# A change to a kernel

A Trainium2 kernel in raw Bass. Each change is traced through the code before it is run; then its result is given, and at the end why.

## The inputs

From the reference program:

~~~python
D_MODEL = 1024
BATCH = 1
SEQ = 256
DEPTH = 2
DEC_BATCH = 8
DEC_SEQ = 1
PAST_LEN = 2048
PAGE_SIZE = 128
N_BRANCH = 4
BRANCH_W = D_MODEL // N_BRANCH
RWKV_N = 64
RWKV_H = BRANCH_W // RWKV_N
RWKV_W_LORA = 32
RWKV_A_LORA = 32
RWKV_G_LORA = 64
RWKV_COLS = 3 * BRANCH_W + RWKV_W_LORA + RWKV_A_LORA + RWKV_G_LORA
RWKV_GN_EPS = 64e-5
ML_DH = 64
ML_H = BRANCH_W // ML_DH
ML_CONV = 4
GLA_H = 4
GLA_DV = BRANCH_W // GLA_H
GLA_DK = GLA_DV // 2
GLA_LORA = 16
GLA_TAU = 16.0
RG_BLOCKS = 4
RG_BW = BRANCH_W // RG_BLOCKS
RG_CONV = 4
RG_C = 8.0
CHUNK = 64
D_FF = 2816
N_EXPERTS = 8
TOP_K = 2
N_DENSE = (DEPTH + 1) // 2
N_MOE = DEPTH // 2
DN_ALPHA = (2 * DEPTH) ** 0.25
DN_BETA = (8 * DEPTH) ** -0.25
LN_EPS = 1e-5
IN_SIZES = (
    RWKV_COLS,
    2 * BRANCH_W,
    BRANCH_W,
    BRANCH_W,
    ML_H,
    ML_H,
    GLA_H * GLA_DK,
    GLA_H * GLA_DK,
    BRANCH_W,
    BRANCH_W,
    GLA_LORA,
    BRANCH_W,
    BRANCH_W,
    N_BRANCH * D_MODEL,
)
~~~

The reference program's inputs, by name, type and shape:

~~~text
x_prompt: float32 [1, 256, 1024]
x_sample: float32 [8, 1, 1024]
state_rwkv_shift: float32 [2, 8, 896]
state_rwkv_S: float32 [2, 8, 4, 64, 64]
state_mlstm_conv: float32 [2, 8, 3, 512]
state_mlstm_C: float32 [2, 8, 4, 64, 64]
state_mlstm_n: float32 [2, 8, 4, 64]
state_mlstm_m: float32 [2, 8, 4]
state_gla_S: float32 [2, 8, 4, 32, 64]
state_rglru_conv: float32 [2, 8, 3, 256]
state_rglru_h: float32 [2, 8, 256]
w_in: float32 [2, 1024, 7320]
b_in: float32 [2, 7320]
rwkv_mu: float32 [2, 896]
rwkv_w0: float32 [2, 256]
rwkv_w_up: float32 [2, 32, 256]
rwkv_a0: float32 [2, 256]
rwkv_a_up: float32 [2, 32, 256]
rwkv_g_up: float32 [2, 64, 256]
rwkv_k_k: float32 [2, 256]
rwkv_k_a: float32 [2, 256]
rwkv_r_k: float32 [2, 4, 64]
rwkv_ln_w: float32 [2, 256]
rwkv_ln_b: float32 [2, 256]
mlstm_conv_w: float32 [2, 4, 512]
mlstm_conv_b: float32 [2, 512]
mlstm_norm_w: float32 [2, 256]
gla_alpha_up: float32 [2, 16, 128]
gla_alpha_b: float32 [2, 128]
gla_norm_w: float32 [2, 256]
rglru_conv_w: float32 [2, 4, 256]
rglru_conv_b: float32 [2, 256]
rglru_wa: float32 [2, 4, 64, 64]
rglru_ba: float32 [2, 256]
rglru_wx: float32 [2, 4, 64, 64]
rglru_bx: float32 [2, 256]
rglru_lambda: float32 [2, 256]
w_branch: float32 [2, 4, 256, 1024]
w_out: float32 [2, 1024, 1024]
ln1_g: float32 [2, 1024]
ln1_b: float32 [2, 1024]
ffn_wg: float32 [1, 1024, 2816]
ffn_wu: float32 [1, 1024, 2816]
ffn_wd: float32 [1, 2816, 1024]
moe_router: float32 [1, 1024, 8]
moe_router_b: float32 [1, 8]
moe_wg: float32 [1, 8, 1024, 2816]
moe_wu: float32 [1, 8, 1024, 2816]
moe_wd: float32 [1, 8, 2816, 1024]
ln2_g: float32 [2, 1024]
ln2_b: float32 [2, 1024]
~~~

## The kernel

This version passes the check below. Parts that the changes do not touch are left out, as marked.

~~~python
from contextlib import ExitStack
import numpy as np
import concourse.bass as bass
from concourse import mybir
F32 = mybir.dt.float32
F32R = mybir.dt.float32r
I32 = mybir.dt.int32
U32 = mybir.dt.uint32
ALU = mybir.AluOpType
ACT = mybir.ActivationFunctionType
AX_X = mybir.AxisListType.X
P = 128
D = 1024
KT = D // P
DEPTH = 2
TP, TD = 256, 8
T = TP + TD
FF = 2816
NE = 8
# ... lines 20 to 26 left out
NM = NU + NG
# ... lines 28 to 33 left out
FC = FF // 256
# ... lines 35 to 49 left out
    at, = (gate for gate, name in TAILS.items() if name == tail)
# ... lines 51 to 82 left out
LOW = 32
# ... lines 84 to 103 left out
def pos(item, last=False):
    return (LAST_ORDER if last else ORDER).index(item)
# ... lines 106 to 114 left out
    at = 0
# ... lines 116 to 122 left out
NPAR = _cols()
CC = {}
def _const_cols():
    at = 0
# ... lines 127 to 132 left out
NCON = _const_cols()
SCRATCH = -(-CC["bo"] // 8) * 8
# ... lines 135 to 149 left out
    row, at = s % 64, np.arange(64)[None, :]
# ... lines 151 to 166 left out
class Steps:
    def __init__(self, nc, ctx, engine, table):
        self.engine = engine
        self.first, self.count, self.sem, self.fired, self.seen = {}, {}, {}, {}, {}
        for name, n in table:
            g = self.group(name, n)
            if g not in self.sem:
                self.sem[g] = ctx.enter_context(nc.semaphore(f"{g}_{engine}"))
# ... lines 175 to 180 left out
    def step(self, name, i=0):
        if RECORD:
            self.seen[name] = self.seen.get(name, 0) + 1
            return self.scratch, 1
        g, first = self.first[name]
        assert self.fired[g] % self.count[g] == first + i, (self.engine, name, i, self.fired[g], self.count[g], first)
        self.fired[g] += 1
        return self.sem[g], 1
    def at(self, name, l, i=0):
        if RECORD:
            return self.scratch, 1
        g, first = self.first[name]
        return self.sem[g], l * self.count[g] + first + i + 1
# ... lines 194 to 234 left out
def mid(ap, n):
    return ap.unsqueeze(1).broadcast_to([ap.shape[0], n, ap.shape[1]])
def program(nc, A, O):
    with ExitStack() as ctx:
# ... lines 239 to 244 left out
        def sem(name):
            return ctx.enter_context(nc.semaphore(name))
        pe_of = Steps(nc, ctx, "pe", PE_TABLE)
        act_of = Steps(nc, ctx, "act", ACT_TABLE)
        dve_of = Steps(nc, ctx, "dve", DVE_TABLE)
        if RECORD:
            for st in (pe_of, act_of, dve_of):
                st.scratch = sem(f"rec_{st.engine}")
        act_link, dve_link, tail_link = sem("act_link"), sem("dve_link"), sem("tail_link")
        hi_done, lo_done, x_hi, x_lo = sem("hi_done"), sem("lo_done"), sem("x_hi"), sem("x_lo")
        const_in, router_in, x_in = sem("const_in"), sem("router_in"), sem("x_in")
        par_in, layer_in = sem("par_in"), sem("layer_in")
# ... lines 257 to 274 stand in the diff
        slots = sb("slots", [P, SLOTS, SLOT])
        con = sb("con", [P, NCON])
        par = sb("par", [P, NPAR])
        half = sb("half", [P, NPAR])
        lora = sb("lora", [P, 256])
        alup = sb("alup", [P, P])
        rgw = sb("rgw", [P, 4, P])
        X = sb("X", [P, KT, T])
        V8 = sb("V8", [P, KT, T])
        small = sb("small", [P, 612])
        count_i = sb("count_i", [1, 4], I32)
        SQ8 = sb("SQ8", [P, KT, T])
# ... lines 287 to 303 left out
        HEH, HEL = sb("HEH", [P, 2, 256], F32R, at=where["V8"]), sb("HEL", [P, 2, 256], F32R)
        YEH = sb("YEH", [P, D], F32R, at=where["con"] + 4 * SCRATCH)
        PLT = sb("PLT", [P, 2, T], F32R)
        YEL = sb("YEL", [P, D], F32R, at=where["half"])
# ... lines 308 to 319 left out
        mA = ctx.enter_context(nc.psum_tensor("mA", [P, 4, 512], F32))
        mW = ctx.enter_context(nc.psum_tensor("mW", [P, 4, 512], F32))
        WF = mW[:, :, :].rearrange("p a b -> p (a b)")
        def C(name, n=P, rows=P):
            return con[0:rows, CC[name]:CC[name] + n]
        mean_of, mean_of_half = (C(name, 1).broadcast_to([P, P]) for name in ("mean", "mean4"))
# ... lines 326 to 356 left out
        router = sm(KT, NE)
        rbias = sm(NE)
        sq8 = SQ8[:, :, :].rearrange("p a b -> p (a b)")
        ar = Area(SCR)
# ... lines 361 to 366 left out
        ar = Area(SCR, 2 * LGN)
# ... lines 368 to 375 left out
        ar = Area(SCR, TAIL_AT + 64 + 1536)
# ... lines 377 to 383 left out
        ar = Area(SCR, 2 * LGN)
# ... lines 385 to 392 left out
        ar = Area(SCR, TAIL_AT + 64)
        GS, GXX = ar(TD, 64), ar(2, TD, 64)
        ar = Area(SCR)
# ... lines 396 to 408 left out
        ar = Area(SCR, 7 * T)
# ... lines 410 to 415 left out
        OO = V8[:, 0:6, :]
        OT = SQ8[:, 0:6, :]
# ... lines 418 to 422 left out
        HF, FTH = (V8[:, i:i + 4, :].rearrange("p (a b) t -> p a b t", a=2) for i in (0, 4))
        ar = Area(places)
        LOG, TOP = ar(3, NE), ar(3, 8)
        TIX = ar(24).bitcast(U32).rearrange("p (a b) -> p a b", a=3)
        IXF = ar(3, 8)
# ... lines 428 to 437 stand in the diff
        HT, ETH = ar(2, 256), ar(2, 256)
        weights, last_user, landings, splits = [], {}, [0] * SLOTS, [0]
        class Weight:
# ... lines 441 to 471 left out
        for l in range(DEPTH):
            for n, item in enumerate(PAIRS):
                if item[0] == "u":
                    source, user = A["w_in"][l, item[1] // 2], pe_of.at("u.tile", l, 2 * n + 1)
                else:
                    _, g, q = item
# ... lines 478 to 497 left out
        def used(m, j):
            return weights_used, m * PAIR + (j + 1 + XSLOTS)
        def x_ready(l, i, p):
            return act_of.at("ln.x", l, 3 * i + p) if p < 3 else dve_of.at("ln.x", l, i)
# ... lines 502 to 509 left out
        def _(sp):
            sp.dma_start(X[:, :, :], A["x"]).then_inc(x_in, 16)
            for i, w in enumerate(weights):
# ... lines 513 to 515 left out
                if i == 1:
                    sp.dma_start(con[:, :], A["const"]).then_inc(const_in, 16)
            def load_expert(m, row, j, item):
                if m is not None:
                    sp.wait_ge(*used(m, j - XSLOTS))
# ... lines 521 to 532 left out
            tail = last_pair(sp)
# ... lines 534 to 546 left out
        def _(pool):
# ... lines 548 to 614 left out
        TRI, ONES = HEL[:, 0, 0:P], HEL[:, 0, P:2 * P]
        MASKED = HEL[:, 1, 0:3 * NE].rearrange("p (a b) -> p a b", a=3)
        TURNED = WF[:, 1024:2048], WF[:, 0:1024], mA[:, 2:4, :].rearrange("p a b -> p (a b)")
        LAST_BANKS = mW[:, 2:4, 0:T], mA[:, 0:2, 0:T], mA[:, 2:4, 0:T], mW[:, 2:4, 0:T]
        def moe_scalar(act, nact):
            def round_weights(m, j):
                act.wait_ge(*landed(m, j))
                act.wait_ge(*used(m, hi_user_before(j)))
                nact.activation(WH[:, HI_SLOT[j % PAIR], :], expert_slot(j), ACT.Copy).then_inc(weights_hi, 1)
            def keep_rows(n, part):
                act.wait_ge(rows_gathered, 2 * n + (part + 1))
                nact.activation(YE[:, 512 * part:512 * part + 512], mW[:, 3 - part, :], ACT.Copy).then_inc(rows_kept, 1)
# ... lines 627 to 631 left out
            nact.activation(ONES, C("ones", P), ACT.Copy).then_inc(tri_rounded, 1)
            for i in range(2):
                act.wait_ge(rows_turned, i + 1)
                nact.activation(XTH[:, i, :], TURNED[i], ACT.Copy).then_inc(rows_hi, 1)
            act.wait_ge(rows_turned, 3)
            act.wait_ge(tail_cleared, 1)
            nact.activation(XTL[LOW:LOW + TD, 2, :], TURNED[2][LOW:LOW + TD, :], ACT.Copy).then_inc(rows_hi, 1)
            nact.activation(XTH[0:TD, 2, :], TURNED[2][LOW:LOW + TD, :], ACT.Copy).then_inc(rows_hi, 1)
            act.wait_ge(top_known, 3)
# ... lines 641 to 643 left out
            ins.then_inc(top_exp, 1)
# ... lines 645 to 648 left out
            nact.activation(YEH[:, :], X[:, 0:4, :].rearrange("p a b -> p (a b)")[:, 0:D], ACT.Copy).then_inc(down_kept, 1)
            def keep_turned(m, u, c, last=False):
                b = (FC * u + c) % 2
                act.wait_ge(hidden_turned, (2 * m + u) * FC + (c + 3))
                if c >= 2:
                    act.wait_ge(*used(m, pos((0, u, c - 2, 2), last)))
                elif c == 1:
                    act.wait_ge(*used(m, pos((0, 0, FC - 1, 2)) if u else pos((0, 1, FC - 1, 2)) - PAIR))
                nact.activation(HEH[:, b, :], mA[:, 2 + b, 0:256], ACT.Copy).then_inc(turned_hi, 1)
            def bend(m, u, c, up):
                b = (FC * u + c) % 2
                act.wait_ge(*used(m, up))
                act.wait_ge(hidden, (2 * m + u) * FC + (c + 1))
                nact.activation(ETH[:, b, :], mA[:, b, 0:256], ACT.Tanh, scale=0.5).then_inc(tanh_done, 1)
# ... lines 663 to 668 left out
            tail = last_pair(act)
            def experts(m, last):
                for u in range(2):
                    n = 2 * m + u
                    more = not (last and u)
                    for c, items in chunk_steps(u, last):
# ... lines 675 to 684 left out
                        if c == 9 and more:
                            act.wait_ge(scattered, n * KT + KT)
# ... lines 687 to 689 left out
                        if up >= 0 or c == FC:
                            keep_turned(m, u, c - 1, last and u)
                        if c == 10 and more:
                            round_tokens(n + 1, 1 - u, 1)
# ... lines 694 to 707 stand in the diff
            linked = [0]
            def link(ins):
                linked[0] += 1
                ins.then_inc(act_link, 1)
                act.wait_ge(act_link, linked[0])
            def store(dst, src):
                act.dma_start(dst, src).then_inc(state_out, 16)
            SQUARES = (slice(0, 4), slice(4, 6), slice(6, 7), slice(7, 8))
            LAST_SQUARES = tuple(slice(2 * p, 2 * p + 2) for p in range(4))
            def round_x(half):
                tiles = slice(4 * half, 4 * half + 4)
                nact.activation(XH[:, tiles, :], X[:, tiles, :], ACT.Copy).then_inc(x_hi, 1)
            act.wait_ge(x_in, 16)
            for half in range(2):
                round_x(half)
            for l in range(DEPTH):
# ... lines 724 to 727 left out
                act.wait_ge(*dve_of.at("u.half", l))
# ... lines 729 to 732 left out
                def inverse_root(name, tiles, var, eps):
                    act.wait_ge(*pe_of.at(f"{name}.var", l))
                    nact.activation(OT[:, tiles, :], var, ACT.Ln, bias=C(eps, 1)).then_inc(*act_of.step(f"{name}.log"))
                    act.wait_ge(*act_of.at(f"{name}.log", l))
                    nact.activation(OT[:, tiles, :], OT[:, tiles, :], ACT.Exp, scale=-0.5).then_inc(*act_of.step(f"{name}.root"))
                def tail(gate):
# ... lines 739 to 759 left out
                def streamed():
                    u = gate = split = 0
                    for n, item in enumerate(PAIRS):
                        while split < len(PAIRS) - PLAIN and split + PLAIN <= n + HI_AHEAD[split]:
# ... lines 764 to 767 left out
                            for half in range(2):
                                nact.activation(halves_of(w.rounded, half), halves_of(w.raw, half), ACT.Copy).then_inc(hi_done, 1)
                                yield
                            split += 1
                        for q in range(2):
# ... lines 773 to 777 left out
                            else:
# ... lines 779 to 781 left out
                                nact.activation(GT[:, gate % GR, :], acc("gate", l, gate), ACT.Tanh, scale=0.5,
                                                bias=hc("bgate", KT * item[1] + 2 * item[2] + q))\
# ... lines 784 to 800 left out
                for j in range(4):
                    ins = nact.activation(RT[:, j, :], mW[:, j, 0:T], ACT.Tanh, scale=0.5,
                                          bias=hc("rba", j) if j < 2 else hc("rbx", j - 2))
# ... lines 804 to 829 left out
                nact.activation(MOG, MOG, ACT.Tanh, scale=0.5).then_inc(*act_of.step("ml.og"))
# ... lines 831 to 849 left out
                nact.activation(GTH, GGS, ACT.Tanh, scale=0.5).then_inc(*act_of.step("gl.og"))
# ... lines 851 to 860 left out
                nact.activation(TH[64:128, :], U[64:128, TLO, :], ACT.Tanh, scale=0.5).then_inc(*act_of.step("rw.lora"))
                nact.activation(NRM[:, 0, :], U[:, TK, :], ACT.Square, scale=pc("kk", 0))
                nact.activation(NRM[:, 1, :], U[:, TK + 1, :], ACT.Square, scale=pc("kk", 1)).then_inc(*act_of.step("rw.ksq"))
# ... lines 864 to 877 left out
                nact.activation(NRM, NRM, ACT.Exp, scale=-0.5).then_inc(*act_of.step("rw.kroot"))
# ... lines 879 to 905 left out
                store(O["rS"][l], SS[:, :, NC, :])
                head_norm("n0", slice(0, 2))
                fill("rest")
                def norm(i):
# ... lines 910 to 916 stand in the diff
                            act.wait_ge(*dve_of.at(("mg.out", "ff.down")[i], l, n + 4))
                        nact.activation(V8[:, tiles, :], SQ8[:, tiles, :], ACT.Square).then_inc(*act_of.step("ln.sq", 4 * i + n))
                    if l and i:
                        act.wait_ge(*pe_of.at("ln.var", l, i))
                        nact.activation(V8[:, 3, :], mW[:, 1, 0:T], ACT.Sqrt, bias=C("eps", 1)).then_inc(*act_of.step("ln.sqrt", i))
                    else:
                        act.wait_ge(*pe_of.at("ln.delta", l, i))
                        nact.activation(V8[:, 2, :], shift_bank(l, i), ACT.Square).then_inc(*act_of.step("ln.dsq", i))
                        act.wait_ge(*dve_of.at("ln.var", l, i))
                        nact.activation(V8[:, 3, :], V8[:, 3, :], ACT.Sqrt, bias=C("eps", 1)).then_inc(*act_of.step("ln.sqrt", i))
                    for p in range(4 if l == i == 0 else 3):
                        act.wait_ge(*dve_of.at("ln.scaled", l, 4 * i + p))
                        for j in (2 * p, 2 * p + 1):
                            ins = nact.activation((XH if l == i == 0 else X)[:, j, :], SQ8[:, j, :], ACT.Identity,
                                                  scale=pc(f"ln{i + 1}g", j), bias=pc(f"ln{i + 1}b", j))
# ... lines 932 to 935 left out
                    if l == 0 and i == 1:
                        for p in range(4):
                            act.wait_ge(*x_ready(l, i, p))
# ... lines 939 to 951 left out
                if l == DEPTH - 1:
                    act.wait_ge(*dve_of.at("ms.sum", l, 3))
# ... lines 954 to 976 left out
        def moe_vector(dve, v, link, linked):
            MUL, ADD, SUB, MAX, EQ = ALU.mult, ALU.add, ALU.subtract, ALU.max, ALU.is_equal
            def split_rows(i, part=slice(0, D)):
                dve.wait_ge(rows_hi, i + 1 if i < 2 else 4)
                if i < 2:
                    v.tensor_tensor(XTL[:, i, part], TURNED[i][:, part], XTH[:, i, part].bitcast(F32), SUB).then_inc(rows_lo, 1)
                else:
                    low = slice(LOW, LOW + TD)
                    v.tensor_tensor(XTH[low, 2, part], TURNED[2][low, part], XTL[low, 2, part].bitcast(F32), SUB)\
                        .then_inc(rows_lo, 1)
# ... lines 987 to 1000 stand in the diff
            link(ins)
            for tiles, n in blocks:
                k = tiles.stop - tiles.start
                for choice, dst in enumerate((MASK, TMPE)):
                    ins = v.tensor_tensor(dst[0:n, tiles, :], mid(C("iota", NE, n), k),
                                          IXF[0:n, tiles, choice:choice + 1].broadcast_to([n, k, NE]), EQ)
            link(ins)
            for tiles, n in blocks:
                v.tensor_tensor(MASKED[0:n, tiles, :], MASK[0:n, tiles, :], TMPE[0:n, tiles, :], ADD)\
                    .then_inc(masked, tiles.stop - tiles.start)
# ... lines 1011 to 1024 stand in the diff
                    ins = v.tensor_scalar(PL[:, i, :], con[:, CC["iota"] + 1:CC["iota"] + 1 + P], RANK[:, i, bass.ds(n, 1)], None, EQ)
                ins.then_inc(placed, 1)
            def place_gates(n):
# ... lines 1028 to 1031 left out
            def turned(n, u, bank=mW[:, 2, 0:T]):
                dve.wait_ge(placeT_pe, n + 1)
                v.tensor_reduce(GSLOT[:, u:u + 1], bank, AX_X, MAX)
                v.tensor_scalar(PLT[:, u, :], bank, 0.0, None, ALU.is_gt).then_inc(placeT_ready, 1)
            def add(n, i, bank=mW[:, 2:4, 0:T]):
                dve.wait_ge(scattered, n * KT + (i + 2))
                v.tensor_tensor(SQ8[:, i:i + 2, :], SQ8[:, i:i + 2, :], bank, ADD).then_inc(scatter_added, 1)
            def keep_low(n, u):
                dve.wait_ge(down_kept, n + 1)
                v.scalar_tensor_tensor(YEL[:, :], WF[:, 0:1024], GSLOT[:, u:u + 1], YEH[:, :].bitcast(F32), MUL, SUB)\
                    .then_inc(down_low, 1)
            def split_tokens(n, u, part):
                dve.wait_ge(gather_kept, 2 * n + (part + 1))
# ... lines 1045 to 1059 stand in the diff
            link(v.tensor_scalar(CNT[0:1, 3:4], CNT[0:1, 1:2], float(NE // 2), -1.0, MUL, ADD))
            v.tensor_copy(count_i[0:1, 0:1], CNT[0:1, 3:4]).then_inc(rounds_known, 1)
            split_tokens(0, 0, 1)
            dve.wait_ge(top_exp, 1)
            for i in range(3):
# ... lines 1065 to 1068 left out
                i8 = C("iota", NE, n)
                v.tensor_scalar(GATE[0:n, i, 0:NE], i8, IXF[0:n, i, 0:1], TW[0:n, i, 1:2], EQ, MUL)
                link(v.tensor_scalar(LOG[0:n, i, :], i8, IXF[0:n, i, 1:2], TW[0:n, i, 0:1], EQ, MUL))
                ins = v.tensor_tensor(GATE[0:n, i, 0:NE], GATE[0:n, i, 0:NE], LOG[0:n, i, :], ADD)
            link(ins)
            for k in (1, 2):
                v.tensor_copy(GATE[:, :, NE * k:NE * k + NE], GATE[:, :, 0:NE])
# ... lines 1076 to 1078 left out
            dve.sem_inc(scatter_added, 1)
            dve.sem_inc(hidden, 2)
            def split_turned(m, u, c):
                b = (FC * u + c) % 2
                dve.wait_ge(turned_hi, (2 * m + u) * FC + (c + 1))
                v.tensor_tensor(HEL[:, b, :], mA[:, 2 + b, 0:256], HEH[:, b, :].bitcast(F32), SUB).then_inc(turned_lo, 1)
            def gate(m, u, c):
                b, g = (FC * u + c) % 2, (2 * m + u) * FC + (c + 1)
                dve.wait_ge(tanh_done, g)
                v.scalar_tensor_tensor(ETH[:, b, :], ETH[:, b, :], 1.0, mA[:, b, 0:256], ADD, MUL).then_inc(gated, 1)
                dve.wait_ge(gated, g)
                dve.wait_ge(hidden_turned, g)
                v.tensor_tensor(HT[:, b, :], ETH[:, b, :], mA[:, b, 256:512], MUL).then_inc(hidden, 1)
# ... lines 1092 to 1097 left out
            tail = last_pair(dve)
            def experts(m, last):
                for u in range(2):
                    n = 2 * m + u
                    more = not (last and u)
                    for c, items in chunk_steps(u, last):
                        x = next_chunk(u, c) + (1,)
                        up = pos(x, last) if x in items else -1
# ... lines 1106 to 1111 stand in the diff
                        if c == 9 and more:
                            turned(n + 1, 1 - u)
                        if c == 10 and more:
                            split_tokens(n + 1, 1 - u, 0)
# ... lines 1116 to 1120 left out
                        if up >= 0 or c == FC:
                            split_turned(m, u, c - 1)
                        if c == 10 and more:
                            split_tokens(n + 1, 1 - u, 1)
# ... lines 1125 to 1143 stand in the diff
            linked = [0, 0]
            def link(ins):
                linked[0] += 1
                links[0] += 1
                own = linked[0]
                ins.then_inc(dve_link, 1)
                between[0](f"link{links[0]}")
                dve.wait_ge(dve_link, own)
# ... lines 1152 to 1155 left out
            MUL, ADD, SUB, MAX = ALU.mult, ALU.add, ALU.subtract, ALU.max
# ... lines 1157 to 1286 left out
            def streamed():
                l, up, n, behind = layer[0], 0, 0, []
                for item in STREAM:
# ... lines 1290 to 1308 left out
                    _, g, q2 = item
# ... lines 1310 to 1338 left out
            for l in range(DEPTH):
# ... lines 1340 to 1408 left out
                v.tensor_tensor_scan(row(0), C("ones", TP, 4), f[:, 0:TP], 0.0, MUL, ADD)
# ... lines 1410 to 1546 left out
                def halves(x):
# ... lines 1548 to 1623 left out
                def split_ffn(i):
                    w = of_ffn[i]
                    dve.wait_ge(*w.hi(1))
                    v.tensor_tensor(w.low, w.raw, w.rounded.bitcast(F32), SUB).then_inc(lo_done, 2)
                def finish(n, i, kind, name):
                    halves = [slice(0, 4), slice(4, 8)]
                    if i == 4:
                        dve.wait_ge(*pe_of.at("ln.mean", l, n))
# ... lines 1632 to 1642 left out
                    if i == 3:
                        v.tensor_tensor(V8[:, 0, :], V8[:, 0, :], SQ8[:, i, :], ADD).then_inc(*dve_of.step("ln.sum", n))
# ... lines 1645 to 1653 left out
                    if i == 6:
                        v.tensor_tensor(V8[:, 1, :], V8[:, 1, :], SQ8[:, 6, :], ADD)
                        dve.wait_ge(*act_of.at("ln.sq", l, 4 * n + 2))
                        v.tensor_tensor(V8[:, 0, :], V8[:, 0, :], V8[:, 6, :], ADD).then_inc(*dve_of.step("ln.squares", n))
                for i in range(KT):
# ... lines 1659 to 1661 left out
                    if l == DEPTH - 1 and i == 0:
# ... lines 1663 to 1666 left out
                        v.memset(GSLOT, 0.0)
                        v.memset(PLT[:, 1, :].bitcast(F32), 0.0)
                        v.memset(XTH[0:LOW + TD, 2, :].bitcast(F32), 0.0).then_inc(tail_cleared, 1)
                        link(v.memset(RANK, -1.0))
                    if l == DEPTH - 1 and i < AHEAD:
                        split_weights(dve, v, 0, i)
                def norm(i):
                    pairs = [slice(2 * p, 2 * p + 2) for p in range(4)]
                    def centre(p):
                        return v.tensor_tensor(SQ8[:, pairs[p], :], SQ8[:, pairs[p], :], mid(shift_bank(l, i), 2), SUB)
                    def scale(p):
                        v.tensor_tensor(SQ8[:, pairs[p], :], SQ8[:, pairs[p], :], mid(V8[:, 3, :], 2), MUL)\
                            .then_inc(*dve_of.step("ln.scaled", 4 * i + p))
                    def shape(p):
                        for j in (2 * p, 2 * p + 1):
# ... lines 1682 to 1691 stand in the diff
                        dve.wait_ge(*pe_of.at("ln.var", l, i))
                        v.tensor_tensor(V8[:, 3, :], mW[:, 1, 0:T], V8[:, 2, :], SUB).then_inc(*dve_of.step("ln.var", i))
                        centre(0)
                        link(centre(1))
                    dve.wait_ge(*act_of.at("ln.sqrt", l, i))
                    link(v.reciprocal(V8[:, 3, :], V8[:, 3, :]))
                    scale(0)
                    scale(1)
                    if l == i == 0:
                        dve.wait_ge(*dve_of.at("ln.scaled", l, 1))
                        for p in range(4):
                            if p < 2:
                                link(centre(2 + p))
# ... lines 1705 to 1720 left out
                if l == 0:
                    for c in range(FC):
# ... lines 1723 to 1732 left out
                        tiles = slice(2 * c, 2 * c + 2)
                        link(v.tensor_copy(HH[:, tiles, :], HF[:, c % 2, :, :]))
                        v.tensor_tensor(HL[:, tiles, :], HF[:, c % 2, :, :], HH[:, tiles, :].bitcast(F32), SUB)\
# ... lines 1736 to 1743 left out
                        if p < 3:
                            split_ffn(2 * FC + 3 * p + 4)
                            split_ffn(2 * FC + 3 * p + 5)
                else:
# ... lines 1748 to 1787 stand in the diff
                    m = P if i < 2 else TD
                    ins = nc.tensor.transpose(bank[:, P * i:P * i + m], PG[0:m, i, :], C("ident", m, m))
                ins.then_inc(placeT_pe, 1)
            def gather_rows(n, part, first=False):
                if part and not first:
                    pe.wait_ge(placeT_ready, n + 1)
                for i in range(3):
                    if first and (i or not part):
                        pe.wait_ge(rows_lo, 2 * part + (i + 1))
                    m = P if i < 2 else LOW + TD
# ... lines 1798 to 1805 left out
                    ins = nc.tensor.transpose(mW[:, 3 - part, P * k:P * k + P], YE[:, f:f + P], C("ident"))
                ins.then_inc(gathered, 1)
            def scatter(n, i, placed):
                pe.wait_ge(scatter_added, n * 4 + (i // 2 + 1))
                for q in range(2):
                    mm(mW[:, 2 + q, 0:T], YEH[:, P * (i + q):P * (i + q) + P], placed, True, False)
                    mm(mW[:, 2 + q, 0:T], YEL[:, P * (i + q):P * (i + q) + P], placed, False, True).then_inc(scattered, 1)
# ... lines 1813 to 1822 left out
                    ins = nc.tensor.transpose(mA[:, 2 + b, P * q:P * q + P], HT[:, b, P * q:P * q + P], C("ident"))
                ins.then_inc(hidden_turned, 1)
            def down(m, u, c, last):
                n, j, b2 = 2 * m + u, pos((0, u, c, 2), last), (FC * u + c) % 2
                if c == 0:
                    pe.wait_ge(down_low, n + 1)
# ... lines 1829 to 1853 left out
            turn_hidden(0, 0, 0)
            tail = last_pair(pe)
            def experts(m, last):
                for u in range(2):
# ... lines 1858 to 1863 stand in the diff
                        for item in items:
                            part = item[3]
                            if part == 2:
                                if item[2] == c - 2:
# ... lines 1868 to 1870 left out
                                down(m, u, item[2], last)
                            else:
                                gate_up(m, u, c, part, pos(item, last))
                        if c == 2:
                            turn_hidden(m, u, 1)
                        if c == 8 and more:
                            pe.wait_ge(scatter_added, n * 4 + 5)
                            turn_placement(n + 1)
                            gather_rows(n + 1, 0)
                        if c == 9 and more:
                            gather_rows(n + 1, 1)
                            turn_rows(n + 1, 0)
            with pe.Fori(0, tail) as m:
# ... lines 1884 to 1905 stand in the diff
                return nc.tensor.matmul(out, w, x, start=start, stop=stop, skip_group_check=True)
            def turn(out, x, n=P):
                return nc.tensor.transpose(out, x, C("ident", n, n))
            def free(n):
# ... lines 1910 to 1937 left out
            def keep_clock(n, bank=mW[:, 3, 0:T]):
                for _ in range(n):
                    mm(bank, C("ident"), con[:, 0:T])
            bo = C("bo")
            pe.wait_ge(x_in, 16)
            for l in range(DEPTH):
# ... lines 1944 to 1946 left out
                def mean_of_first(n):
                    pe.wait_ge(*dve_of.at("ln.sum", l, n))
                    mm(mW[:, 0, 0:T], mean_of_half, V8[:, 0, :]).then_inc(*pe_of.step("ln.mean", n))
                def tail_of(name):
# ... lines 1951 to 1968 left out
                    if name in ("ml.mean", "ml.var", "gl.var"):
# ... lines 1970 to 1975 left out
                        for k in range(2):
                            ins = mm(into(k)[:, 0:T], C("bom"), (OO if name == "ml.mean" else OT)[:, first + k, :])
                            if k:
                                ins.then_inc(*pe_of.step({"ml.mean": "n1.mean", "ml.var": "n1.var", "gl.var": "n2.var"}[name]))
# ... lines 1980 to 2009 left out
                def streamed():
                    n = up = 0
                    for item in STREAM:
# ... lines 2013 to 2027 left out
                        _, g, q2 = item
# ... lines 2029 to 2206 left out
                def half(i):
# ... lines 2208 to 2413 left out
def lay_out(i):
    f = {k: np.asarray(x) for k, x in i.items()}
    L = DEPTH
# ... lines 2417 to 2424 left out
    bias = np.zeros((L, NM * P), np.float32)
# ... lines 2426 to 2456 left out
    rgw = np.zeros((L, P, 4, P), np.float32)
# ... lines 2458 to 2494 left out
    return tuple(np.ascontiguousarray(a) for a in out)
# ... lines 2496 to 2505 left out
~~~

## The check

Each version is built for the chip and then run in the instruction-level simulator with its race detector on. The run must end, and the outputs must be finite and agree with the reference within bounds. A version can fail by a data race, a semaphore race, a deadlock, NaN or inf, wrong values, a read of memory that it has not written, or a refusal by the build. The simulator fills memory that was never written with NaN and refuses most reads of bytes that still belong to an earlier tile.

## Change 1, to the kernel above

~~~diff
--- before.py
+++ after.py
@@ -257,18 +257,18 @@
         ml_state_in, gl_state_in, rw_state_in = sem("ml_state_in"), sem("gl_state_in"), sem("rw_state_in")
         state_out, decoded_out = sem("state_out"), sem("decoded_out")
         slot_in = [sem(f"slot_in{i}") for i in range(XSLOTS)]
-        tri_rounded = sem("tri_rounded")
-        logits_done, rows_turned, rows_hi, rows_lo = sem("logits_done"), sem("rows_turned"), sem("rows_hi"), sem("rows_lo")
-        top_known, top_exp, masked, ranked = sem("top_known"), sem("top_exp"), sem("masked"), sem("ranked")
+        router_kept, router_made, tri_rounded = sem("router_kept"), sem("router_made"), sem("tri_rounded")
+        rows_turned, rows_hi, rows_lo = sem("rows_turned"), sem("rows_hi"), sem("rows_lo")
+        top_known, top_exp, masked = sem("top_known"), sem("top_exp"), sem("masked")
         rounds_known, rows_begun = sem("rounds_known"), sem("rows_begun")
-        ranks_copied, tail_cleared = sem("ranks_copied"), sem("tail_cleared")
+        tail_cleared = sem("tail_cleared")
         placed, place_ready, placeT_pe, placeT_ready = sem("placed"), sem("place_ready"), sem("placeT_pe"), sem("placeT_ready")
         rows_gathered, rows_kept = sem("rows_gathered"), sem("rows_kept")
         gathered, gather_kept, gather_split = sem("gathered"), sem("gather_kept"), sem("gather_split")
         weights_used, weights_hi, weights_lo = sem("weights_used"), sem("weights_hi"), sem("weights_lo")
         tanh_done, gated, hidden = sem("tanh_done"), sem("gated"), sem("hidden")
         hidden_turned, turned_hi, turned_lo = sem("hidden_turned"), sem("turned_hi"), sem("turned_lo")
-        last_centred = sem("last_centred")
+        last_centred, last_sums = sem("last_centred"), sem("last_sums")
         down_low = sem("down_low")
         down_kept, scattered, scatter_added = sem("down_kept"), sem("scattered"), sem("scatter_added")
         XH, XL = sb("XH", [P, KT, T], F32R), sb("XL", [P, KT, T], F32R)
@@ -428,10 +428,12 @@
         TW = ar(3, 2)
         MASK, TMPE = ar(3, NE), ar(3, NE)
         GATE, RANK = ar(3, 3 * NE + 1), ar(3, 3 * NE + 1)
-        CNT = ar(8)
+        CNT, ROW = ar(8), ar(2)
+        LT = rgw[:, :, :].rearrange("p a b -> p (a b)")[:, 0:T]
         GSLOT = ar(2)
         ar = Area(con, SCRATCH)
         YE = ar(D)
+        SUMS, SUM = YE[:, 0:2 * T].rearrange("p (a b) -> p a b", a=2), YE[:, 2 * T:3 * T]
         ar.at += 2 * T
         PG = ar(3, P)
         ar = Area(V8[:, :, :].rearrange("p a b -> p (a b)"), 1024)
@@ -694,14 +696,17 @@
                         for j in ahead:
                             if up <= j - AHEAD < at[-1] or j - AHEAD == at[-1] and c < FC + 1:
                                 round_weights(m, j)
-                    act.wait_ge(*used(m, pos((0, u, FC - 1, 2), last)))
-                    nact.activation(YEH[:, :], WF[:, 0:1024], ACT.Identity, scale=GSLOT[:, u:u + 1]).then_inc(down_kept, 1)
                     if more:
+                        act.wait_ge(*used(m, pos((0, u, FC - 1, 2), last)))
+                        nact.activation(YEH[:, :], WF[:, 0:1024], ACT.Identity, scale=GSLOT[:, u:u + 1]).then_inc(down_kept, 1)
                         round_weights(m, at[-1] + AHEAD)
             with act.Fori(0, tail) as m:
                 experts(m, False)
             with act.Fori(tail, tail + 1) as m:
                 experts(m, True)
+            act.wait_ge(last_sums, 4)
+            nact.activation(YE[:, 512:1024], WF[:, 512:1024], ACT.Identity, scale=GSLOT[:, 1:2], bias=ROW[:, 1:2])\
+                .then_inc(down_kept, 1)
         @block.scalar
         def _(act):
             nact = nc.scalar
@@ -910,7 +915,7 @@
                     nact.activation(lam4[:, 0:1], C("eps", 1), ACT.Sqrt)
                     for n, tiles in enumerate(LAST_SQUARES if l and i else SQUARES):
                         if l and i:
-                            act.wait_ge(last_centred, n + 1)
+                            act.wait_ge(last_centred, n + 5)
                         elif n == 0:
                             act.wait_ge(*dve_of.at("ln.centred", l, i))
                         else:
@@ -987,14 +992,20 @@
             blocks = (slice(0, 2), P), (slice(2, 3), TD)
             def eights(bank, tiles, n):
                 return mA[0:n, bank, NE * tiles.start:NE * tiles.stop].rearrange("p (a b) -> p a b", b=NE)
-            dve.wait_ge(logits_done, 1)
-            for i in range(3):
-                n = P if i < 2 else TD
-                ins = v.max(TOP[0:n, i, :], mA[0:n, 0, NE * i:NE * i + NE])
+            dve.wait_ge(router_made, 1)
+            v.tensor_copy(LT[0:NE, :], mA[0:NE, 0, 0:T]).then_inc(router_kept, 1)
+            dve.wait_ge(router_in, 32)
+            dve.wait_ge(router_made, 2)
+            for tiles, n in blocks:
+                ins = v.tensor_tensor(LOG[0:n, tiles, :], eights(1, tiles, n), mid(rbias[0:n, :], tiles.stop - tiles.start), ADD)
             link(ins)
             for i in range(3):
                 n = P if i < 2 else TD
-                ins = v.max_index(TIX[0:n, i, :], TOP[0:n, i, :], mA[0:n, 0, NE * i:NE * i + NE])
+                ins = v.max(TOP[0:n, i, :], LOG[0:n, i, :])
+            link(ins)
+            for i in range(3):
+                n = P if i < 2 else TD
+                ins = v.max_index(TIX[0:n, i, :], TOP[0:n, i, :], LOG[0:n, i, :])
             link(ins)
             for tiles, n in blocks:
                 ins = v.tensor_copy(IXF[0:n, tiles, :], TIX[0:n, tiles, :])
@@ -1011,14 +1022,17 @@
             for tiles, n in blocks:
                 v.tensor_tensor(TW[0:n, tiles, 0:1], TOP[0:n, tiles, 1:2], TOP[0:n, tiles, 0:1], SUB)\
                     .then_inc(top_known, tiles.stop - tiles.start)
+            halves = slice(0, D // 2), slice(D // 2, D)
             split_rows(0)
+            split_rows(1, halves[0])
             dve.wait_ge(masked, 3)
-            dve.wait_ge(ranked, 1)
+            dve.wait_ge(router_made, 3)
             for tiles, n in blocks:
-                ins = v.scalar_tensor_tensor(RANK[0:n, tiles, 0:NE], eights(1, tiles, n), 1.0, MASKED[0:n, tiles, :].bitcast(F32), ADD, MUL)
+                ins = v.scalar_tensor_tensor(RANK[0:n, tiles, 0:NE], eights(0, tiles, n), 1.0,
+                                             MASKED[0:n, tiles, :].bitcast(F32), ADD, MUL)
             link(ins)
-            v.tensor_copy(RANK[LOW:LOW + TD, 2, 0:NE], RANK[0:TD, 2, 0:NE]).then_inc(ranks_copied, 1)
-            dve.wait_ge(ranks_copied, 1)
+            v.tensor_copy(RANK[LOW:LOW + TD, 2, 0:NE], RANK[0:TD, 2, 0:NE]).then_inc(router_kept, 1)
+            dve.wait_ge(router_kept, 2)
             def place_tokens(n):
                 dve.wait_ge(rows_gathered, 2 * n)
                 for i in range(3):
@@ -1045,15 +1059,15 @@
                 v.tensor_tensor(XEL[:, u, 4 * part:4 * part + 4, :], mW[:, 3 - part, :].rearrange("p (k n) -> p k n", k=4),
                                 XEH[:, u, 4 * part:4 * part + 4, :].bitcast(F32), SUB).then_inc(gather_split, 1)
             place_tokens(0)
-            for half in (slice(0, D // 2), slice(D // 2, D)):
-                for i in (1, 2):
-                    split_rows(i, half)
+            split_rows(2, halves[0])
+            for i in (1, 2):
+                split_rows(i, halves[1])
+            v.tensor_reduce(CNT[0:1, 0:1], mA[0:1, 0, 3 * NE:4 * NE], AX_X, MAX)
             link(v.tensor_scalar(SQ8[:, :, :], X[:, :, :], 2 * ALPHA, None, MUL))
             split_tokens(0, 0, 0)
             for k in (1, 2):
                 ins = v.tensor_scalar(RANK[:, :, NE * k:NE * k + NE], RANK[:, :, 0:NE], -float(P * k), None, ADD)
             link(ins)
-            link(v.tensor_reduce(CNT[0:1, 0:1], mA[0:1, 1, 3 * NE:4 * NE], AX_X, MAX))
             v.tensor_scalar(CNT[0:1, 1:2], CNT[0:1, 0:1], float(P), 1.0, ALU.is_gt, ADD)
             link(v.tensor_scalar(CNT[0:1, 2:3], CNT[0:1, 0:1], float(2 * P), None, ALU.is_gt))
             link(v.tensor_tensor(CNT[0:1, 1:2], CNT[0:1, 1:2], CNT[0:1, 2:3], ADD))
@@ -1106,6 +1120,15 @@
                         ahead = [j for j in (pos(item, last) + AHEAD for item in items) if more or j < PAIR]
                         if 3 <= c < 7:
                             add(n, 2 * (c - 3))
+                        if last and u and c == 7:
+                            dve.wait_ge(scatter_added, m * 8 + 9)
+                            v.tensor_tensor(SUMS, SQ8[:, 0:2, :], SQ8[:, 2:4, :], ADD).then_inc(last_sums, 1)
+                        if last and u and c in (8, 9):
+                            dve.wait_ge(last_sums, c - 7)
+                            v.tensor_tensor(SUMS, SUMS, SQ8[:, 2 * c - 12:2 * c - 10, :], ADD).then_inc(last_sums, 1)
+                        if last and u and c == 10:
+                            dve.wait_ge(last_sums, 3)
+                            v.tensor_tensor(SUM, SUMS[:, 0, :], SUMS[:, 1, :], ADD).then_inc(*dve_of.step("ln.sum", 1))
                         if c == 7 and more:
                             place_tokens(n + 1)
                             place_gates(n + 1)
@@ -1125,19 +1148,25 @@
                         for j in ahead:
                             if j - AHEAD >= up and not (c == FC + 1 and j == ahead[-1]):
                                 split_weights(dve, v, m, j)
-                    keep_low(n + 1, u)
                     if more:
+                        keep_low(n + 1, u)
                         split_weights(dve, v, m, ahead[-1])
             with dve.Fori(0, tail) as m:
                 experts(m, False)
             with dve.Fori(tail, tail + 1) as m:
                 experts(m, True)
+            dve.wait_ge(*pe_of.at("ln.mean", 1, 1))
             for i in range(0, KT, 2):
-                add(tail * 2 + 2, i, LAST_BANKS[i // 2])
-                if i == 2:
-                    dve.wait_ge(scatter_added, tail * 8 + 11)
-                    v.tensor_tensor(V8[:, 0:2, :], SQ8[:, 0:2, :], SQ8[:, 2:4, :], ADD).then_inc(*dve_of.step("ln.sum", 1))
-            dve.wait_ge(scatter_added, tail * 8 + 13)
+                v.tensor_tensor(SQ8[:, i:i + 2, :], SQ8[:, i:i + 2, :], mid(mW[:, 2, 0:T], 2), SUB).then_inc(last_centred, 1)
+            dve.wait_ge(*used(tail, pos((0, 1, FC - 1, 2), True)))
+            link(v.tensor_reduce(ROW[:, 0:1], WF[:, 0:1024], AX_X, ADD))
+            v.tensor_scalar(ROW[:, 1:2], ROW[:, 0:1], GSLOT[:, 1:2], -1.0 / D, MUL, MUL).then_inc(last_sums, 1)
+            dve.wait_ge(last_sums, 4)
+            v.tensor_scalar(YE[:, 0:512], WF[:, 0:512], GSLOT[:, 1:2], ROW[:, 1:2], MUL, ADD).then_inc(down_low, 1)
+            dve.wait_ge(last_centred, 4)
+            for i in range(0, KT, 2):
+                dve.wait_ge(scattered, tail * 16 + (18 + i))
+                v.tensor_tensor(SQ8[:, i:i + 2, :], SQ8[:, i:i + 2, :], LAST_BANKS[i // 2], ADD).then_inc(last_centred, 1)
         @block.vector
         def _(dve):
             v = nc.vector
@@ -1682,10 +1711,7 @@
                             ins = v.tensor_scalar(X[:, j, :], SQ8[:, j, :], pc(f"ln{i + 1}g", j), pc(f"ln{i + 1}b", j), MUL, ADD)
                         return ins
                     if l and i:
-                        dve.wait_ge(*pe_of.at("ln.mean", l, i))
-                        for p in range(4):
-                            centre(p).then_inc(last_centred, 1)
-                        dve.wait_ge(last_centred, 4)
+                        dve.wait_ge(last_centred, 8)
                     else:
                         dve.wait_ge(*pe_of.at("ln.delta", l, i))
                         dve.wait_ge(*act_of.at("ln.dsq", l, i))
@@ -1748,40 +1774,37 @@
                     moe_vector(dve, v, link, linked)
                 norm(1)
         def moe_tensor(pe, mm, keep_clock):
-            blocks = tuple((i, P if i < 2 else TD) for i in range(3))
             pe.wait_ge(router_in, 32)
-            for i, n in blocks:
-                mm(mA[0:n, 0, NE * i:NE * i + NE], C("ones", n, 1), rbias[0:1, :], i == 0, False)
-            def logits(k):
-                for i, n in blocks:
-                    ins = mm(mA[0:n, 0, NE * i:NE * i + NE], X[:, k, P * i:P * i + n], router[:, k, :], False, k == KT - 1)
-                return ins
-            def turn_rows_of_x(i, tiles=range(KT)):
+            for k in range(KT):
+                if k % 2 == 0:
+                    pe.wait_ge(*x_ready(1, 0, k // 2))
+                ins = mm(mA[0:NE, 0, 0:T], router[:, k, :], X[:, k, :], k == 0, k == KT - 1)
+            ins.then_inc(router_made, 1)
+            def turn_logits():
+                pe.wait_ge(router_kept, 1)
+                for i in range(3):
+                    n = P if i < 2 else TD
+                    ins = nc.tensor.transpose(mA[0:n, 1, NE * i:NE * i + NE], LT[0:NE, P * i:P * i + n], C("ident", NE, NE))
+                ins.then_inc(router_made, 1)
+            def turn_rows_of_x(i):
                 first, n = (P * i, P) if i < 2 else (TP - LOW, LOW + TD)
-                for k in tiles:
+                for k in range(KT):
+                    if i == 0 and k == 4:
+                        turn_logits()
                     ins = nc.tensor.transpose(TURNED[i][0:n, P * k:P * k + P], X[:, k, first:first + n], C("ident"))
-                return ins
-            for p in range(4):
-                pe.wait_ge(*x_ready(1, 0, p))
-                logits(2 * p)
-                ins = logits(2 * p + 1)
-                if p == 3:
-                    ins.then_inc(logits_done, 1)
-                ins = turn_rows_of_x(0, range(2 * p, 2 * p + 2))
-            ins.then_inc(rows_turned, 1)
-            for i in (1, 2):
-                turn_rows_of_x(i).then_inc(rows_turned, 1)
-            keep_clock(5, mA[:, 1, 0:T])
+                ins.then_inc(rows_turned, 1)
+            for i in range(3):
+                turn_rows_of_x(i)
+                keep_clock(1, mA[:, 0, 0:T])
             pe.wait_ge(tri_rounded, 1)
             pe.wait_ge(masked, 3)
             for i in range(4):
                 m = (P, P, TD, P)[i]
                 for k in range(min(i + 1, 3)):
                     n = P if k < 2 else TD
-                    ins = mm(mA[0:m, 1, NE * i:NE * i + NE], (TRI if k == i else ONES)[0:n, 0:m],
+                    ins = mm(mA[0:m, 0, NE * i:NE * i + NE], (TRI if k == i else ONES)[0:n, 0:m],
                              MASKED[0:n, k, :], k == 0, k == min(i, 2))
-            ins.then_inc(ranked, 1)
-            keep_clock(5, mA[:, 0, 0:T])
+            ins.then_inc(router_made, 1)
             def turn_placement(n, bank=mW[:, 2, :]):
                 pe.wait_ge(place_ready, n + 1)
                 for i in range(3):
@@ -1858,6 +1881,9 @@
                     n = 2 * m + u
                     more = not (last and u)
                     for c, items in chunk_steps(u, last):
+                        if last and u and c == 11:
+                            pe.wait_ge(*dve_of.at("ln.sum", 1, 1))
+                            mm(mW[:, 2, 0:T], mean_of, SUM).then_inc(*pe_of.step("ln.mean", 1))
                         if 3 <= c < 7:
                             pe.wait_ge(down_low, n + 1)
                             scatter(n, 2 * (c - 3), PLT[:, 1 - u, :])
@@ -1884,22 +1910,17 @@
                 experts(m, False)
             with pe.Fori(tail, tail + 1) as m:
                 experts(m, True)
+            for _ in range(4):
+                mm(mA[:, 0, 0:T], C("ident"), con[:, 0:T])
             pe.wait_ge(down_low, tail * 2 + 3)
             for i in range(0, KT, 2):
-                if i in (0, 6):
-                    pe.wait_ge(scatter_added, tail * 8 + (9 if i == 0 else 10))
+                if i == 4:
+                    pe.wait_ge(down_kept, tail * 2 + 3)
+                if i == 6:
+                    pe.wait_ge(last_centred, 5)
                 for q in range(2):
                     f = P * (i + q)
-                    mm(LAST_BANKS[i // 2][:, q, :], YEH[:, f:f + P], PLT[:, 1, :], True, False)
-                    mm(LAST_BANKS[i // 2][:, q, :], YEL[:, f:f + P], PLT[:, 1, :], False, True).then_inc(scattered, 1)
-            pe.wait_ge(*dve_of.at("ln.sum", 1, 1))
-            for k in (0, 1):
-                mm(mW[:, 0, 0:T], mean_of, V8[:, k, :], k == 0, False)
-            for k in range(4, KT):
-                if k % 2 == 0:
-                    pe.wait_ge(scatter_added, tail * 8 + (12 if k == 4 else 13))
-                ins = mm(mW[:, 0, 0:T], mean_of, SQ8[:, k, :], False, k == KT - 1)
-            ins.then_inc(*pe_of.step("ln.mean", 1))
+                    mm(LAST_BANKS[i // 2][:, q, :], YE[:, f:f + P], PLT[:, 1, :].bitcast(F32)).then_inc(scattered, 1)
         @block.tensor
         def _(pe):
             def mm(out, w, x, start=True, stop=True):
~~~

### Trace

1. The diff, hunk by hunk.
- Semaphores: `logits_done`, `ranked`, `ranks_copied` go; `router_kept`, `router_made`, `last_sums` arrive.
- Views: `ROW` (2 columns), `LT` (264 columns of `rgw`), `SUMS`/`SUM` (columns 0:528 and 528:792 of `YE`).
- ScalarE: the last `YEH` write moves out of the loop as a write of `YE[:, 512:1024]`; squares wait `last_centred` at n+5.
- VectorE: logits copied to `LT`, bias added into `LOG`, ranks read from `mA` bank 0, the count reduce moved up, sums at c = 7 to 10, and a new ending.
- TensorE: logits as [8, 264], three transposes, ranks in bank 0, the mean at c = 11, a plain F32 last scatter.

2. Router start. `mm(mA[0:NE, 0, 0:T], router[:, k, :], X[:, k, :], ...)` gives [8, 264] in one bank, since 264 is below 512. `x_ready(1, 0, k // 2)` is met at k = 0, 2, 4, 6. `router_made` becomes 1 at k = 7. VectorE copies rows 0:8 into `LT` and raises `router_kept` to 1. `LT` covers the gate weights `rgw`; their last user is the layer-1 mixer, upstream of `x_ready(1, 0)`, so that reuse is ordered.

3. Does a later TensorE write destroy bank 0 before the copy? `turn_logits` runs at i = 0, k = 4 with `pe.wait_ge(router_kept, 1)`. The first `keep_clock(1, mA[:, 0, 0:T])` comes after all of i = 0, hence after it. The transposes go to bank 1: [8, 128], [8, 128] and [8, 8] turned with an 8 by 8 identity. VectorE reads bank 1 after `router_made` 2 and bank 0 again only after 3. No conflict.

4. The bias read: `mid(rbias[0:n, :], ...)` with n = 128, where the old code read `rbias[0:1, :]`. Are rows 1 to 127 loaded? The DMA that fills `rbias` is left out and is not in the diff. `rbias = sm(NE)` holds all partitions, and `dve.wait_ge(router_in, 32)` orders the read after both loads. Nothing printed shows a one-row load; this stays the open risk.

5. Top-k. `LOG` is written, linked, read by `max` (8 wide), linked, then by `max_index`. `LOG` is overwritten only later, when the gates are made. The three links put each dependent pair behind a completion, which the Trainium skill requires for a same-engine read after write.

6. Ranks in bank 0. Each i begins with `k == 0` as start, and groups follow one another, so clearing the bank's bits leaves finished data intact (the Trainium skill's PSUM page: bits are cleared, not data). The old clock matmuls on bank 0 after the ranks are removed, so ranks survive. `RANK` waits `router_made` 3.

7. Count reduce on `mA[0:1, 0, 24:32]`. Could chunk 0, which uses bank 0, overwrite it first? The reduce stands before `split_tokens(0, 0, 0)` on VectorE. The waits of `gate_up` are left out; the low half of the tokens it multiplies comes from that later instruction. No printed line lets it start earlier. `rows_lo` counts: (0) 1, (1, first half) 2, (2, first half) 3, then 4 and 5, matching `2 * part + (i + 1)`.

8. `SUMS` in `YE`. `YEH` sits at `where["con"] + 4 * SCRATCH`, the same bytes as `YE`. In the last u the scatters of c = 3 to 6 read `YEH`. `scatter_added` is 1 + 4n before them, and n = 2m + 1 gives 8m + 5 rising to 8m + 9. At c = 7 `dve.wait_ge(scatter_added, m * 8 + 9)` therefore places the write behind every read. Gathered rows in `YE` were turned in u = 0. `more` is false, so nobody rewrites `YEH` there.

9. Sums: c = 7 adds tiles 0:2 and 2:4; c = 8 takes 4:6; c = 9 takes 6:8; waits are 1, 2, then 3 at c = 10. TensorE at c = 11 waits for `ln.sum` and writes `mW` bank 2, whose last readers, the adds, are finished. `down` uses banks 0 and 1. Can it hang? VectorE posts at the top of c = 10, needing TensorE work of earlier steps only, as printed.

10. Ending arithmetic. VectorE subtracts the mean from four pairs: `last_centred` 4. After the last `weights_used` it reduces `WF[:, 0:1024]`, linked; `ROW[:, 1:2]` is minus the gated row mean, `last_sums` 4. Rows become `WF * GSLOT + ROW`, so each row is centred; the mean is linear, and the scattered sum stays centred. u = 1 was set by `turned(n + 1, 1 - u)` at u = 0, so `GSLOT[:, 1:2]` and `PLT[:, 1, :]` are right. Both pointer scalars are F32.

11. Banks at that point: after `last_sums` 4, VectorE reads bank 0 of `mW` and ScalarE bank 1, different banks. ScalarE's write over `SUM` follows the mean matmul through `ln.mean`.

12. Last scatter. `down_low`: 2·tail + 2 after the loops, then 2·tail + 3. `down_kept` likewise; i = 4 starts at column 512 and waits it. `scattered` stands at 16·tail + 16, then 18 + i for each pair. i = 6 reuses `mW` 2:4 and waits `last_centred` 5, the first add. The mean bank 2 was read by the subtractions before `down_low` rose. Squares n wait n + 5: pair n is done. `norm` waits 8.

13. The four clock matmuls read `con[:, 0:264]` while `YE` is written from `SCRATCH`. Overlap? `ident` (128) and `iota` (129 columns, read as `iota + 1` to `+ P`) are needed inside the loop while `YE` is live, so they lie below it. 257 rounds up to 264, so no overlap. They write `mA` bank 0, whose chunk-9 readers finished before chunk 10 was turned and used.

14. Variance later writes `mW` bank 1. ScalarE's read of it is behind `down_kept` at i = 4, so it is closed.

15. Weighing: every printed wait and count agrees. The riskiest new access is `rbias[0:n, :]`, with only `router_in` 32 shown to close it; second is bank 0's reduce, closed by its place before `split_tokens(0, 0, 0)`. The forecast is a pass; a fault, if any, would most likely be a read of unwritten bias rows.

Verdict before the run: it passes the check (chance of passing: 75 in 100).

### Result

The version passed the check. It also gave the right result on a Trainium2 chip.

## Why change 1 passed

A near version failed with a data race:

~~~text
PsumBankConflict: PSUM bank conflict (core 0): DVE READ(mA) and the earlier PE WRITE(mA) both use PSUM bank 0, partitions 0-31, and nothing orders them: the earlier instruction is PE instruction #5698 and engine DVE is only synchronized with PE instructions through #5682.
Prior Instruction I-13306 :  PE Matmult out=[dt.float32@mA_set:[[2048, 128], [1, 512]]] in=[dt.float32r@WH_71_set+1536:[[8192, 128], [1, 512]], dt.float32r@XEL_73_set+384:[[2048, 128], [1, 128]]] start_tensor_calc=False stop_tensor_calc=False tile_size=(128, 128) tile_position=(0, 0)  update:S[weights_used]++1
[cut]
~~~

From that version to this one:

~~~diff
--- before.py
+++ after.py
@@ -1063,4 +1063,5 @@
             for i in (1, 2):
                 split_rows(i, halves[1])
+            v.tensor_reduce(CNT[0:1, 0:1], mA[0:1, 0, 3 * NE:4 * NE], AX_X, MAX)
             link(v.tensor_scalar(SQ8[:, :, :], X[:, :, :], 2 * ALPHA, None, MUL))
             split_tokens(0, 0, 0)
@@ -1068,5 +1069,4 @@
                 ins = v.tensor_scalar(RANK[:, :, NE * k:NE * k + NE], RANK[:, :, 0:NE], -float(P * k), None, ADD)
             link(ins)
-            link(v.tensor_reduce(CNT[0:1, 0:1], mA[0:1, 0, 3 * NE:4 * NE], AX_X, MAX))
             v.tensor_scalar(CNT[0:1, 1:2], CNT[0:1, 0:1], float(P), 1.0, ALU.is_gt, ADD)
             link(v.tensor_scalar(CNT[0:1, 2:3], CNT[0:1, 0:1], float(2 * P), None, ALU.is_gt))
~~~

The easiest place to break is PSUM bank 0 of `mA`, where the new rank matmuls leave the count row and where chunk 0 later writes. The line that keeps it right is `v.tensor_reduce(CNT[0:1, 0:1], mA[0:1, 0, 3 * NE:4 * NE], AX_X, MAX)`, placed before the `SQ8` scaling, whose `link` waits for completion, and before `split_tokens(0, 0, 0)`, which produces tokens that chunk 0 multiplies.

The near version differs only in that line, which stood after the split. Its message names a matmul into bank 0, 512 columns wide, reading `XEL_73_set+384`. With 128 elements per tile that is tile 3, in the half that `split_tokens(0, 0, 0)` writes. Chunk 0 was thus released while the reduce was pending. The message does not name the DVE read, but the moved reduce is the only line that differs, and it reads `mA` bank 0 in partition 0, within the partitions 0-31 that the message gives. DVE was synchronized only through #5682, and the write was #5698.

The old kernel also reduced after the split, but from bank 1; by `b = (FC * u + c) % 2` chunk 0 writes bank 0. What held chunk 1 off is in left-out lines.

The deciding rule comes from the message and the PSUM page: two engines must not use one bank in the same partitions without an order between them.

The trace in hindsight. The forecast was right. Step 7 decided it: it asked whether chunk 0 could overwrite bank 0 and closed that with the reduce's place before `split_tokens(0, 0, 0)`, the ordering the near version lacked. Step 15 ranked this only second, behind the `rbias` rows. Steps that rested on left-out lines or a guess include 2 (last user of `rgw`), 4 (load of `rbias`), 7 (waits of `gate_up`), 9 (the hang argument) and 13 (layout of `con`). The pass settles step 4's doubt about unwritten bias rows and step 9's about a hang for the simulator, and the chip run gave the right result too.

To carry over. When a result is moved to a PSUM bank that a later matmul reuses, check that its last read completes before the increment that lets that matmul start.
